# A change to a kernel

A Trainium2 kernel in raw Bass. Each change is traced through the code before it is run; then its result is given, and at the end why.

## The inputs

From the reference program:

~~~python
D_MODEL = 1024
BATCH = 1
SEQ = 256
DEPTH = 2
HEAD_DIM = 64
ROPE_THETA = 500000.0
ROPE_DIM = HEAD_DIM // 4
NORM_EPS = 1e-6
Q_BLOCK = 128
NEG = -1e30
D_FF = 4 * D_MODEL
A_HEADS = 4
A_NOPE = HEAD_DIM - ROPE_DIM
A_VDIM = HEAD_DIM
A_KV_RANK = 128
IDX_HEADS = 4
IDX_DIM = 32
IDX_ROPE = IDX_DIM // 4
DSA_TOPK = 256
B_WIDTH = 256
S5_GROUP = 16
S5_GROUPS = B_WIDTH // S5_GROUP
S5_STATE = 64
S5_DT_MIN = 1e-3
S5_DT_MAX = 1e-1
C_HEADS = 8
C_KV_HEADS = 2
C_GROUP = C_HEADS // C_KV_HEADS
CMP_BLOCK = 32
CMP_STRIDE = 16
SEL_BLOCK = 64
SEL_TOPN = 16
SEL_FORCE = 1e9
WINDOW = 512
D_MIX = A_HEADS * A_VDIM + B_WIDTH + C_HEADS * HEAD_DIM
IN_SIZES = (
    A_HEADS * HEAD_DIM,
    A_KV_RANK,
    ROPE_DIM,
    IDX_HEADS * IDX_DIM,
    IDX_DIM,
    IDX_HEADS,
    B_WIDTH,
    C_HEADS * HEAD_DIM,
    6 * C_KV_HEADS * HEAD_DIM,
    3 * C_HEADS,
)
N_IN = sum(IN_SIZES)
kernel_name = "hybrid_dsa_s5_nsa_parallel_heads"
~~~

The reference program's inputs, by name, type and shape:

~~~text
x: float32 [1, 256, 1024]
positions: int32 [1, 256]
ln1_g: float32 [2, 1024]
w_in: float32 [2, 1024, 2124]
kv_norm_g: float32 [2, 128]
w_uk: float32 [2, 128, 4, 48]
w_uv: float32 [2, 128, 4, 64]
s5_lambda_re: float32 [2, 16, 64]
s5_lambda_im: float32 [2, 16, 64]
s5_log_step: float32 [2, 16]
s5_b_re: float32 [2, 16, 64, 16]
s5_b_im: float32 [2, 16, 64, 16]
s5_c_re: float32 [2, 16, 16, 64]
s5_c_im: float32 [2, 16, 16, 64]
s5_d: float32 [2, 16, 16]
s5_glu_w: float32 [2, 256, 256]
s5_glu_b: float32 [2, 256]
cmp_pos_k: float32 [2, 32, 64]
cmp_pos_v: float32 [2, 32, 64]
cmp_k_w1: float32 [2, 2048, 64]
cmp_k_w2: float32 [2, 64, 64]
cmp_v_w1: float32 [2, 2048, 64]
cmp_v_w2: float32 [2, 64, 64]
gain_a: float32 [2, 256]
gain_b: float32 [2, 256]
gain_c: float32 [2, 512]
w_out: float32 [2, 1024, 1024]
ln2_g: float32 [2, 1024]
w_up: float32 [2, 1024, 4096]
w_down: float32 [2, 4096, 1024]
final_g: float32 [1024]
~~~

## The kernel

This version passes the check below. Parts that the changes do not touch are left out, as marked.

~~~python
from contextlib import ExitStack
import numpy as np
import concourse.bass as bass
from concourse import mybir
F32 = mybir.dt.float32
F32R = mybir.dt.float32r
I32 = mybir.dt.int32
ALU = mybir.AluOpType
ACT = mybir.ActivationFunctionType
AX = mybir.AxisListType
PART = 128
D_MODEL = 1024
SEQ = 256
DEPTH = 2
# ... lines 15 to 19 left out
HD = 64
ROT = HD // 4
HALF = ROT // 2
A_HEADS, A_RANK, A_NOPE = 4, 128, HD - ROT
# ... lines 24 to 29 left out
CQ = 8
NC = SEQ // CQ
C_HEADS, C_KV, C_GRP = 8, 2, 4
# ... lines 33 to 45 left out
O_VS = O_KS + C_KV * HD
O_KW = O_VS + C_KV * HD
O_VW = O_KW + C_KV * HD
O_GT = O_VW + C_KV * HD
N_IN = O_GT + 3 * C_HEADS
RING = 4
PIECE = 1024
TILES = [(O_CQ - 512, 512), (0, O_CQ - 512), (O_CQ, 512), (O_KC, 512), (O_KC + 512, N_IN - O_KC - 512)]
# ... lines 54 to 69 left out
N_B, N_PARAMS = 2, 7
# ... lines 71 to 77 left out
    def __init__(self, sem, per, seed=0):
        self.sem, self.per, self.seed, self.made = sem, per, seed, 0
    def by(self, ins, n=1):
        ins.then_inc(self.sem, n)
        self.made += n
        return ins
    def at(self, layer, k):
        return layer * self.per + (self.seed + k)
class Steps:
    def __init__(self, eng, sem):
        self.eng, self.sem, self.n = eng, sem, 0
    def __call__(self, ins, wait=True):
# ... lines 90 to 93 left out
    def all(self):
        self.eng.wait_ge(self.sem, self.n)
def trunk(nc, x_in, positions, ln1_g, w_in, kv_norm_g, w_uk, w_uv, s5_lambda_re, s5_lambda_im,
# ... lines 97 to 100 left out
    with ctx:
        def sb(name, shape, dt=F32):
            return ctx.enter_context(nc.sbuf_tensor(name, shape, dt))
        def sig(name, per, seed=0):
            return Signal(ctx.enter_context(nc.semaphore(name)), per, seed)
        with ExitStack() as split:
# ... lines 107 to 126 stand in the diff
        x = sb("x", [PART, TT, D_MODEL])
# ... lines 128 to 130 left out
        proj = sb("proj", [PART, TT, N_IN])
# ... lines 132 to 135 left out
        ident = sb("ident", [PART, PART])
# ... lines 137 to 142 stand in the diff
        cadd = sb("cadd", [PART, TT, 16])
        cone = sb("cone", [PART, TT, 16])
        half_neg = sb("half_neg", [PART, 8])
# ... lines 146 to 157 left out
        kvg, glb, s5d = vcol[:, :, 48:49], vcol[:, :, 49:51], vcol[:, :, 51:53]
# ... lines 159 to 163 left out
        ukv = sb("ukv", [PART, 448])
        glw = sb("glw", [PART, 2, S5_W])
        w1 = sb("w1", [PART, 2, 16, HD])
# ... lines 167 to 169 left out
        sp = sb("sp", [PART, 24, PAIRS])
# ... lines 171 to 176 left out
        bd = sb("bd", [PART, 2, PAIRS, 2, 16])
# ... lines 178 to 183 stand in the diff
        uu = sb("uu", [PART, S5_G, NC])
# ... lines 185 to 189 left out
        rg = sb("rg", [PART, 6])
# ... lines 191 to 196 stand in the diff
        cprob = sb("cprob", [PART, 3, SEQ])
# ... lines 198 to 200 left out
        cn = sb("cn", [PART, TT, A_RANK])
        ak = sb("ak", [PART, TT, A_HEADS, HD])
        av = sb("av", [PART, TT, A_HEADS, HD])
        gt = sb("gt", [PART, 3, C_KV * 16])
# ... lines 205 to 210 left out
        pcT = cprob[:, 2, :]
# ... lines 212 to 230 left out
        pb = [ctx.enter_context(nc.psum_tensor(f"pb{i}", [PART, 512], F32)) for i in range(8)]
        x_loaded = [sig(f"x_loaded{b}", 0) for b in range(4)]
        pos_loaded = sig("pos_loaded", 0)
        consts = sig("consts", 0)
        ident_made, freq_set, zeros = sig("ident_made", 0), sig("freq_set", 0), sig("zeros", 0)
        first0, params0 = sig("first0", 0), sig("params0", 0)
# ... lines 237 to 249 left out
        tile_sb = sig("tile_sb", len(TILES))
        prep_b = sig("prep_b", 1)
        prep_w, prep_r, prep_c = sig("prep_w", 1), sig("prep_r", 1), sig("prep_c", 1)
# ... lines 253 to 263 left out
        ct_sb = sig("ct_sb", 1)
# ... lines 265 to 269 left out
        sw_sb = sig("sw_sb", 1)
        xs_ps = sig("xs_ps", 1)
        xs_read = sig("xs_read", 1)
        ez_made = sig("ez_made", 1)
        rk_ps = sig("rk_ps", 1)
        rk_sb = sig("rk_sb", 1)
        rk_out = [sig(f"rk_out{i}", 0) for i in range(DEPTH)]
        tk_in = [sig(f"tk_in{i}", 0) for i in range(DEPTH)]
        ix_roped, a_roped = sig("ix_roped", 1), sig("a_roped", 1)
        q_roped, ks_roped, kw_roped = sig("q_roped", 1), sig("ks_roped", 1), sig("kw_roped", 1)
        cn_made = sig("cn_made", 1)
        cT_ps = sig("cT_ps", 1)
        cT_sb = sig("cT_sb", 1)
# ... lines 283 to 286 left out
        kv_ps = sig("kv_ps", 2)
        kv_sb = sig("kv_sb", 2)
        q_copied = sig("q_copied", 1)
        q_ps, q_sb = sig("q_ps", 2), sig("q_sb", 2)
        cq_ps, cq_sb = sig("cq_ps", 2), sig("cq_sb", 2)
        k_ps, k_sb = sig("k_ps", 2), sig("k_sb", 2)
        kvc_ps, kvc_sb = sig("kvc_ps", 1), sig("kvc_sb", 1)
        ak_ps, ak_sb = sig("ak_ps", 1), sig("ak_sb", 1)
        aq_ps, aq_sb = sig("aq_ps", 1), sig("aq_sb", 1)
# ... lines 296 to 298 left out
        tanh_in = sig("tanh_in", 1)
        tanh_c = sig("tanh_c", 1)
        c2_ps = sig("c2_ps", 1)
        c2_sb = sig("c2_sb", 1)
        cs_ps = sig("cs_ps", 1)
        cs_max = sig("cs_max", 1)
        cs_exp = sig("cs_exp", 1)
        pc_made = sig("pc_made", 1)
        pcT_ps = sig("pcT_ps", 1)
        pcT_sb = sig("pcT_sb", 1)
# ... lines 309 to 330 left out
        glu_th = sig("glu_th", 1)
        b_made = sig("b_made", 1)
        osq = sig("osq", 2)
        st_ps = sig("st_ps", 2)
        c_open = sig("c_open", 1)
        relu_sb = sig("relu_sb", CHUNKS)
        zsq_sb = sig("zsq_sb", CHUNKS)
        zhi_sb = sig("zhi_sb", CHUNKS)
        zlo_sb = sig("zlo_sb", CHUNKS)
# ... lines 340 to 349 left out
        C_PAIRS = C_HEADS
        def load_b(eng, lyr, s):
            for i, bsrc in enumerate((s5_b_re, s5_b_im)):
                eng.dma_start(braw[:, i], bsrc[lyr].rearrange("(j g) p h -> (g p) j h", g=2)).then_inc(s.sem, 16)
# ... lines 354 to 358 left out
        def input_rows(eng, lyr):
            for t in range(TT):
                for q in range(4):
                    eng.dma_start(uc[32 * q + 16 * t:32 * q + 16 * t + 16],
                                  proj[:, t, O_U + 64 * q:O_U + 64 * q + 64]).then_inc(uc_in[lyr].sem, 16)
        def lag_rows(eng, lyr):
            for j in range(2):
                eng.dma_start(rk_hbm[lyr][:, 8 * j:8 * j + 8, :].rearrange("i g n -> g i n"),
                              rk[:, j, :]).then_inc(rk_out[lyr].sem, 16)
            eng.wait_ge(rk_out[lyr].sem, 32)
            for s in range(CQ):
                eng.dma_start(tk[16 * s:16 * s + 16, :, s:CQ, :].rearrange("p g s o -> p g (s o)"),
                              rk_hbm[lyr][:, :, 0:PART - 16 * s]).then_inc(tk_in[lyr].sem, 16)
        def load_params(eng, lyr, s, parts=("rows", "k", "v")):
            loads = []
            def ld(dst, src):
                loads.append(eng.dma_start(dst, src).then_inc(s.sem, 16))
# ... lines 376 to 392 left out
        def out_rows(k):
# ... lines 394 to 400 stand in the diff
            sp.dma_start(pos_i[:], positions.rearrange("o (t p) -> p (o t)", p=PART)).then_inc(pos_loaded.sem, 16)
# ... lines 402 to 414 left out
            for g in range(C_KV):
                sp.dma_start(vrow_b[4:8, :, HD * g:HD * g + HD],
                             gain_c.rearrange("l (g j d) -> g j l d", g=C_KV, d=HD)[g]).then_inc(rows_b.sem, 16)
# ... lines 418 to 678 left out
        def _(act):
# ... lines 680 to 703 left out
            for b in range(4):
                cols = slice(b * SEQ, (b + 1) * SEQ)
# ... lines 706 to 716 left out
            for L in range(DEPTH):
# ... lines 718 to 733 left out
                if L:
# ... lines 735 to 740 stand in the diff
# ... lines 741 to 754 left out
                def c_table(lyr, bank):
                    act.wait_ge(ct_ps.sem, ct_ps.at(lyr, 1))
                    for g in range(2):
                        for i in range(2):
                            m = act.activation(
                                ct[64 * g:64 * g + 64, lyr, i].rearrange("p (a j) h -> p a j h", a=2),
                                pb[bank][64 * g:64 * g + 64, i * SEQ:(i + 1) * SEQ]
                                .rearrange("p (a j g h) -> p g a j h", a=2, j=4, g=2)[:, g], ACT.Copy, scale=1.0 - 2 * i)
                            if (g, i) != (1, 1):
                                step(m, False)
                    ct_sb.by(m)
# ... lines 766 to 795 left out
                def s5_tables():
                    act.wait_ge(sw_ps.sem, sw_ps.at(L, 1))
                    for i, b in enumerate((1, 2, 3, 0)):
                        m = act.activation(w1_zone[:, i * 512:(i + 1) * 512], pb[b][:], ACT.Copy)
                        if i < 3:
                            step(m, False)
                    sw_sb.by(m)
                def q_copy():
                    act.wait_ge(tile_sb.sem, tile_sb.at(L, 3))
                    act.wait_ge(sw_ps.sem, sw_ps.at(L, 1))
                    q_copied.by(act.activation(cqr, proj[:, :, O_CQ:O_CQ + 512], ACT.Copy))
                def q_turned():
                    for i in range(2):
                        act.wait_ge(q_ps.sem, q_ps.at(L, i + 1))
# ... lines 810 to 816 stand in the diff
                def kvc_turned():
                    act.wait_ge(kvc_ps.sem, kvc_ps.at(L, 1))
                    for kv in range(2):
                        for g in range(2):
                            for par in range(2):
                                m = act.activation(
                                    kvc[64 * par:64 * par + 64, kv, g, :],
                                    pb[6][64 * g:64 * g + 64, kv * SEQ + par:(kv + 1) * SEQ:2], ACT.Copy)
                                if (kv, g, par) != (1, 1, 1):
                                    step(m, False)
# ... lines 827 to 839 stand in the diff
                def aq_turned():
                    act.wait_ge(aq_ps.sem, aq_ps.at(L, 1))
                    aq_sb.by(act.activation(aqT.rearrange("p a b -> p (a b)"), pb[4][:], ACT.Copy))
                u_turned()
                if L:
                    s5_tables()
# ... lines 846 to 864 stand in the diff
# ... lines 865 to 870 left out
                D = int(L == 0)
                for p in range(UNITS + 2):
# ... lines 873 to 884 left out
                    if p >= 2:
# ... lines 886 to 889 left out
                        for m in range(2):
                            w = act.activation(pT[:, 2 * (v % 2) + m, :], pb[2 + m][:, 0:384], ACT.Copy)
                            if m == 0:
# ... lines 893 to 929 stand in the diff
                            m = act.activation(y2[:, k * SEQ:(k + 1) * SEQ], pb[7][:, k * SEQ:(k + 1) * SEQ],
                                               ACT.Tanh, scale=0.25, bias=glb[:, L, k:k + 1])
# ... lines 932 to 934 left out
                    if p == 10:
                        act.wait_ge(b_made.sem, b_made.at(L, 1))
                        split(0, 2)
                        act.wait_ge(c_open.sem, c_open.at(L, 1))
                        split(2, 2)
                    if p == 11:
                        act.wait_ge(pv_done.sem, pv_done.at(L, C_PAIRS))
# ... lines 942 to 969 left out
                for c in range(2, CHUNKS):
                    if L < DEPTH - 1 and c == 2:
# ... lines 972 to 977 stand in the diff
                for n in range(down_at(CHUNKS - 1), PIECES):
                    hi(L, n)
            for t in range(TT):
                for half in range(2):
                    act.wait_ge(x_new.sem, x_new.at(DEPTH - 1, 12 + 2 * t + half + 1))
# ... lines 983 to 988 left out
        def _(dve):
# ... lines 990 to 1023 left out
            def turn():
                step.all()
                dve.wait_ge(ident_made.sem, 1)
# ... lines 1027 to 1032 stand in the diff
                        step(dve.tensor_copy(cos_t[:, :, d * n:(d + 1) * n], ang[:, :, a:a + n]))
# ... lines 1034 to 1050 left out
            for L in range(DEPTH):
# ... lines 1052 to 1078 left out
                P = [t.rearrange("p (i n) -> p i n", i=2) for t in (dtmp[:, 4], dtmp[:, 5], proj[:, 0, O_U - 256:O_U + 256],
                                                                   proj[:, 1, O_U - 256:O_U + 256])]
                c2, s2 = (rot[:, i].rearrange("p j c -> p (j c)").unsqueeze(1).to_broadcast([PART, 2, SEQ]) for i in range(2))
# ... lines 1082 to 1088 stand in the diff
                    step.all()
                    dve.wait_ge(xs_read.sem, xs_read.at(L, 1))
                    tt(P[2][:, 0], P[0][:, 0], P[1][:, 1], ALU.add, False)
                    tt(P[2][:, 1], P[0][:, 1], P[1][:, 0], ALU.subtract)
# ... lines 1093 to 1098 stand in the diff
                    for g in range(2):
                        h = slice(64 * g, 64 * g + 64)
# ... lines 1101 to 1105 left out
                    dve.wait_ge(ez_made.sem, ez_made.at(L, 1))
                def s5_lags():
# ... lines 1108 to 1115 left out
                def index_heads():
                    dve.wait_ge(tile_sb.sem, tile_sb.at(L, 1))
# ... lines 1118 to 1129 left out
                def latent_heads():
                    dve.wait_ge(tile_sb.sem, tile_sb.at(L, 2))
# ... lines 1132 to 1136 left out
                    dve.wait_ge(a_roped.sem, a_roped.at(L, 1))
                def latent():
# ... lines 1139 to 1145 left out
                def queries():
# ... lines 1147 to 1150 left out
                def keys(tiles, o, s):
                    dve.wait_ge(tile_sb.sem, tile_sb.at(L, tiles))
                    v = heads_of(proj, o, 2, HD)[:, :, :, 0:ROT]
                    A, B = rope(None, v, 2, rc, rs, HALF)
                    s.by(dve.tensor_tensor(v, A, B, ALU.add))
                    dve.wait_ge(s.sem, s.at(L, 1))
                def index_sum():
# ... lines 1158 to 1164 left out
                                         ALU.mult, ALU.add), t == 1)
# ... lines 1166 to 1171 stand in the diff
                            src = kvc[:, kv, g, :].rearrange("p (n q) -> p q n", q=8)
# ... lines 1173 to 1188 left out
                def a_mask():
# ... lines 1190 to 1193 left out
                def y_cube():
                    dve.wait_ge(y_sq.sem, y_sq.at(L, 1))
                    y_in.by(stt(y2, yt, 1.0, pb[7][:], ALU.add, ALU.mult))
                def y_gelu():
                    dve.wait_ge(y_th.sem, y_th.at(L, 1))
                    y_g.by(stt(yc, y2, 1.0, pb[7][:], ALU.add, ALU.mult))
                def y_half():
                    dve.wait_ge(yk_sb.sem, yk_sb.at(L, 1))
                    yk_half.by(dve.tensor_scalar(yt, yg, 0.25, None, ALU.mult))
                def y_glu():
                    dve.wait_ge(yk_half.sem, yk_half.at(L, 1))
                    dve.wait_ge(glu_th.sem, glu_th.at(L, 1))
# ... lines 1206 to 1212 stand in the diff
                    ts(gt[:, 0, :], gt[:, 0, :], 0.5, None, ALU.mult, wait=False)
                def c_gelu():
# ... lines 1215 to 1217 left out
                    gelu_c.by(dve.tensor_copy(gvr[:].rearrange("p (j g) n -> p j g n", g=2),
                                              gt[:, 1, :].rearrange("p (g n) -> p g n", g=2).unsqueeze(1)
                                              .to_broadcast([PART, 4, 2, 16])))
                def c_keys():
# ... lines 1222 to 1229 stand in the diff
                    for t in range(TT):
# ... lines 1231 to 1234 left out
                def c_probs():
# ... lines 1236 to 1243 left out
                def gates():
# ... lines 1245 to 1247 left out
                def second_weights():
                    if L == 0:
                        dve.wait_ge(params0.sem, 16 * N_PARAMS)
                    for d in range(2):
                        step(dve.tensor_copy(w2d[:, d * HD:(d + 1) * HD], w2[:, 0, :]))
# ... lines 1253 to 1264 stand in the diff
                for n in range(8, 20):
# ... lines 1266 to 1279 stand in the diff
                    if p < UNITS:
# ... lines 1281 to 1378 left out
            dve.wait_ge(x_new.sem, x_new.at(DEPTH, 0))
            scaled(1)
        @block.tensor
        def _(pe):
            pe.nop().then_inc(used.sem, RING)
            pe.wait_ge(ident_made.sem, 1)
            def mm(o, l, r, start, stop):
                return pe.matmul(o, l, r, start=start, stop=stop, skip_group_check=True)
# ... lines 1387 to 1396 left out
            for L in range(DEPTH):
                def ready(n):
                    pe.wait_ge(lo_made.sem, lo_made.at(L, n + 1))
                def transpose_x(k_new, stage):
                    for b in range(4):
# ... lines 1402 to 1409 left out
                        xT_ps.by(m)
# ... lines 1411 to 1417 stand in the diff
                    for q in range(4):
                        n = 4 * i + q
                        ready(n)
                        if i == 0:
                            pe.wait_ge(h_lo_made.sem, h_lo_made.at(L, 2 * q + 2))
                        for kk in range(2):
                            k = 2 * q + kk
                            for t in range(TT):
                                o = pb[4 + 2 * (i % 2) + t][:, 0:w]
                                tok = slice(t * PART, (t + 1) * PART)
                                m = mm3(o, h_hi[:, k, tok], h_lo[:, k, tok], w_hi[:, n % RING, kk * w:(kk + 1) * w],
# ... lines 1429 to 1436 stand in the diff
                    for lyr in range(DEPTH):
                        m = pe.transpose(pb[3][:, lyr * 45:lyr * 45 + 45], vrow_b[:, lyr, :], ident[0:45, 0:45])
                    vec_ps.by(m)
                def c_transposed(lyr):
# ... lines 1441 to 1447 stand in the diff
                    c_transposed(0)
# ... lines 1449 to 1454 left out
                def s5_inputs():
                    pe.wait_ge(prep_w.sem, prep_w.at(L, 1))
                    pe.wait_ge(rel_sb.sem, rel_sb.at(L, I_HEADS))
                    for j in range(PAIRS):
                        if j == 6:
                            pe.wait_ge(u_sb.sem, u_sb.at(L, 1))
                        for i in range(2):
                            b = (1, 2, 3, 0)[j // 2]
                            m = pe.transpose(pb[b][:, (2 * (j % 2) + i) * PART:(2 * (j % 2) + i + 1) * PART],
                                             bp[:, j, i].rearrange("p s h -> p (s h)"), ident[:])
# ... lines 1465 to 1475 stand in the diff
                    pe.wait_ge(prep_c.sem, prep_c.at(L, 1))
                    if L == 0:
                        pe.wait_ge(xs_read.sem, xs_read.at(L, 1))
# ... lines 1479 to 1486 left out
                def cols(t, off):
                    return t[:, :, off:off + PART]
                def turned(bank, a, srcs):
                    for src in srcs:
                        for t in range(TT):
                            m = pe.transpose(bank[:, a:a + PART], src[:, t], ident[:])
                            a += PART
                    return m
# ... lines 1495 to 1500 left out
                def index_scores():
                    pe.wait_ge(ix_sb.sem, ix_sb.at(L, 1))
                    if L == 0:
                        pe.wait_ge(ct_sb.sem, ct_sb.at(0, 1))
                    else:
                        pe.wait_ge(rk_sb.sem, rk_sb.at(L, 1))
# ... lines 1507 to 1512 left out
                def q_turned():
                    pe.wait_ge(sw_sb.sem, sw_sb.at(L, 1))
                    pe.wait_ge(q_roped.sem, q_roped.at(L, 1))
                    for i in range(2):
# ... lines 1517 to 1529 stand in the diff
                    kvc_ps.by(turned(pb[6], 0, [cols(proj, O_KC), cols(proj, O_VC)]))
# ... lines 1531 to 1596 stand in the diff
                                j = 2 * q + l // 2
                                m = mm(row(q, l), ez[:, i, j, l % 2, :], ca[:, j, i], False, i == 1)
                    y_ps.by(m)
                def y_turned():
# ... lines 1601 to 1607 left out
                def glu():
# ... lines 1609 to 1613 left out
# ... lines 1614 to 1619 stand in the diff
                    pe.wait_ge(c2_sb.sem, c2_sb.at(L, 1))
# ... lines 1621 to 1624 left out
# ... lines 1625 to 1649 stand in the diff
                        kind, br, b = pairs[p]
                        if p == 0:
                            pe.wait_ge(q_sb.sem, q_sb.at(L, 2))
                            pe.wait_ge(k_sb.sem, k_sb.at(L, 1))
                        else:
                            pe.wait_ge(s_sb.sem, s_sb.at(L, p))
                        if (kind, br) == ("C", 1):
                            pe.wait_ge(k_sb.sem, k_sb.at(L, 2))
                        if kind == "A":
                            pe.wait_ge(ak_sb.sem, ak_sb.at(L, 1))
                            pe.wait_ge(aq_sb.sem, aq_sb.at(L, 1))
# ... lines 1661 to 1666 left out
                    if 2 <= p < UNITS + 2:
                        v = p - 2
                        pe.wait_ge(pn_sb.sem, pn_sb.at(L, v + 1))
                        if v >= 1:
# ... lines 1671 to 1678 stand in the diff
                                                 pn[:, 2 * (v % 2) + m, c * PART:(c + 1) * PART], ident[:])
                        pT_ps.by(w)
                    if p >= 3:
                        v = p - 3
# ... lines 1683 to 1689 stand in the diff
                            vs = [[proj[:, t, col + HD * m:col + HD * m + HD] for m in range(2)] for t in range(TT)]
# ... lines 1691 to 1792 left out
def kernel(**inputs):
# ... lines 1794 to 1797 left out
    for name in _INS:
        a = np.ascontiguousarray(inputs[name])
        arrays[f"in_{name}"] = a
        args.append(nc.dram_tensor(f"in_{name}", a.shape, mybir.dt.from_np(a.dtype), kind="ExternalInput").ap())
# ... lines 1802 to 1805 left out
~~~

## The check

Each version is built for the chip and then run in the instruction-level simulator with its race detector on. The run must end, and the outputs must be finite and agree with the reference within bounds. A version can fail by a data race, a semaphore race, a deadlock, NaN or inf, wrong values, a read of memory that it has not written, or a refusal by the build. The simulator fills memory that was never written with NaN and refuses most reads of bytes that still belong to an earlier tile.

## Change 1, to the kernel above

~~~diff
--- before.py
+++ after.py
@@ -107,20 +107,18 @@
             h_hi, h_lo, z_hi, z_lo = (split.enter_context(nc.sbuf_tensor(name, shape, F32R)) for name, shape in (
                 ("h_hi", [PART, KB, SEQ]), ("h_lo", [PART, KB, SEQ]),
                 ("z_hi", [PART, 2, 4, SEQ]), ("z_lo", [PART, 2, 4, SEQ])))
-        cT = sb("cT", [PART, SEQ])
-        kvc = sb("kvc", [PART, 2, C_KV, PART])
-        cx = sb("cx", [PART, 2, 16, C_KV, 16])
-        spare = sb("spare", [PART, 5 * SEQ])
+        spare = sb("spare", [PART, 12 * SEQ])
         cqT = sb("cqT", [PART, 4, SEQ])
         w1_zone = sb("w1_zone", [PART, 8 * SEQ])
         a_zone = w1_zone[:, 0:6 * SEQ]
         sw = w1_zone[:].rearrange("p (j i n) -> p j i n", j=PAIRS, i=2)
         akT = a_zone[:, 0:2 * SEQ].rearrange("p (a t) -> p a t", a=2)
         aqT = a_zone[:, 4 * SEQ:6 * SEQ].rearrange("p (a t) -> p a t", a=2)
-        vbd = w1_zone[:, 6 * SEQ:8 * SEQ].rearrange("p (h d) -> p h d", h=C_HEADS)
+        vbd = w1_zone[:, 6 * SEQ:6 * SEQ + 2 * HD].rearrange("p (g d) -> p g d", g=C_KV)
         u_zone = sb("u_zone", [PART, 8 * SEQ])
         cqrT = u_zone[:, 0:4 * SEQ].rearrange("p (a t) -> p a t", a=4)
         ikT, iqT = u_zone[:, 4 * SEQ:5 * SEQ], u_zone[:, 5 * SEQ:6 * SEQ]
+        cT = u_zone[:, 6 * SEQ:7 * SEQ]
         kT = u_zone[:, 4 * SEQ:6 * SEQ].rearrange("p (b t) -> p b t", b=2)
         uc = u_zone[:, 0:512].rearrange("p (s n) -> p s n", s=CQ)
         up_ = u_zone[:, 512:1024].rearrange("p (l m) -> p l m", l=4)
@@ -137,6 +135,7 @@
         inv = sb("inv", [PART, 2])
         cmask = sb("cmask", [PART, 384])
         mask8 = sb("mask8", [PART, 8])
+        mask2 = sb("mask2", [PART, C_KV])
         mhalf = sb("mhalf", [PART, 2])
         mquart = sb("mquart", [PART, 4])
         m16 = sb("m16", [PART, 16])
@@ -178,6 +177,7 @@
         ct = sb("ct", [PART, DEPTH, 2, PAIRS, 16])
         tab_zone = sb("tab_zone", [PART, 8 * SEQ])
         cqr = tab_zone[:, 0:TT * C_HEADS * HD].rearrange("p (t n) -> p t n", t=TT)
+        kvc = tab_zone[:, 6 * SEQ:8 * SEQ].rearrange("p (v g n) -> p v g n", v=2, g=C_KV)
         bp = tab_zone[:].rearrange("p (j i s h) -> p j i s h", j=PAIRS, i=2, s=CQ)
         ca = sb("ca", [PART, PAIRS, 2, CQ, 16])
         tk = sb("tk", [PART, S5_G, CQ, 16])
@@ -191,6 +191,7 @@
         stat = sb("stat", [PART, 16])
         pst = sb("pst", [PART, 20])
         yz = sb("yz", [PART, 2, 512])
+        cx = yz[:].rearrange("p v (q g n) -> p v q g n", q=16, g=C_KV)
         ytok = sb("ytok", [PART, TT, S5_W])
         rk = ytok[:, 0, :].rearrange("p (j n) -> p j n", j=2)
         ptmp = sb("ptmp", [PART, 3, 512])
@@ -394,7 +395,7 @@
             src = {0: pb[4], 1: yg, 2: pb[5], 3: pb[6]}[k // 2]
             return src[:, (k % 2) * SEQ:(k % 2 + 1) * SEQ]
         ctx.enter_context(nc.allow_non_contiguous_dma(reason="vectors of parameters, one element a partition"))
-        RK_BANK = (7, 0)
+        RK_BANK, XS_BANK = (7, 0), (7, 2)
         block = ctx.enter_context(nc.Block())
         @block.sync
         def _(sp):
@@ -735,6 +736,8 @@
                     sums(L, 0, sq_sum.by)
                 for n in range(6, 8):
                     hi(L, n)
+                if L == 0:
+                    step(act.activation(sp[:, 23, :], half_neg[:], ACT.Tanh))
                 def tile_out(i):
                     c0, w = TILES[i]
                     act.wait_ge(used.sem, used.at(L, 4 * i + 4))
@@ -810,7 +813,7 @@
                         q_sb.by(act.activation(cqrT[:, 2 * i:2 * i + 2, :].rearrange("p a b -> p (a b)"), pb[i][:], ACT.Copy))
                 def cq_turned(i):
                     act.wait_ge(cq_ps.sem, cq_ps.at(L, i + 1))
-                    cq_sb.by(act.activation(cqT[:, 2 * i:2 * i + 2, :].rearrange("p a b -> p (a b)"), pb[(4, 7)[i]][:], ACT.Copy))
+                    cq_sb.by(act.activation(cqT[:, 2 * i:2 * i + 2, :].rearrange("p a b -> p (a b)"), pb[(4, 6)[i]][:], ACT.Copy))
                 def k_turned(br):
                     act.wait_ge(k_ps.sem, k_ps.at(L, br + 1))
                     k_sb.by(act.activation(kT[:, br], pb[3][:, br * SEQ:(br + 1) * SEQ], ACT.Copy))
@@ -827,13 +830,13 @@
                     kvc_sb.by(m)
                 def latent_turned():
                     act.wait_ge(cT_ps.sem, cT_ps.at(L, 1))
-                    cT_sb.by(act.activation(cT[:], pb[5][:, 0:SEQ], ACT.Copy, scale=kvg[:, L]))
+                    cT_sb.by(act.activation(cT, pb[3][:, 0:SEQ], ACT.Copy, scale=kvg[:, L]))
                 def a_values():
                     for t in range(TT):
                         act.wait_ge(kv_ps.sem, kv_ps.at(L, t + 1))
-                        step(act.activation(ak[:, t, :, ROT:HD], pb[5 + t][:, 0:192].rearrange("p (h n) -> p h n", h=4),
+                        step(act.activation(ak[:, t, :, ROT:HD], pb[2 + t][:, 0:192].rearrange("p (h n) -> p h n", h=4),
                                             ACT.Copy), False)
-                        kv_sb.by(act.activation(av[:, t], pb[5 + t][:, 192:448].rearrange("p (h d) -> p h d", d=HD), ACT.Copy))
+                        kv_sb.by(act.activation(av[:, t], pb[2 + t][:, 192:448].rearrange("p (h d) -> p h d", d=HD), ACT.Copy))
                 def ak_turned():
                     act.wait_ge(ak_ps.sem, ak_ps.at(L, 1))
                     ak_sb.by(act.activation(akT.rearrange("p a b -> p (a b)"), pb[4][:], ACT.Copy))
@@ -846,19 +849,17 @@
                     q_copy()
                 for n in range(16, 20):
                     hi(L, n)
+                    if L == 0 and n == 17:
+                        s5_tables()
+                        q_copy()
                 tile_out(3)
-                if L:
-                    q_turned()
-                else:
-                    s5_tables()
-                    q_copy()
+                q_turned()
+                latent_turned()
+                kvc_turned()
                 k_turned(0)
                 tile_out(4)
-                if L == 0:
-                    q_turned()
                 act.wait_ge(tile_sb.sem, tile_sb.at(L, 5))
                 gate_in.by(act.activation(gate[:], proj[:, :, O_GT:O_GT + 24], ACT.Tanh, scale=0.5))
-                k_turned(1)
                 def split(first, count):
                     for k in K_ORDER[first:first + count]:
                         m = act.activation(o_sq[:, k, :], out_rows(k), ACT.Square)
@@ -893,37 +894,35 @@
                                 step(w, False)
                         pT_sb.by(w)
                     if p == 0:
-                        kvc_turned()
                         cq_turned(0)
-                        latent_turned()
-                        if L < DEPTH - 1:
-                            c_table(L + 1, 2)
+                        cq_turned(1)
                     if p == 1:
                         a_values()
-                    if p == 2:
-                        cq_turned(1)
+                        k_turned(1)
+                        aq_turned()
                         act.wait_ge(tanh_in.sem, tanh_in.at(L, 1))
                         tanh_c.by(act.activation(gt[:, 2, :], gt[:, 1, :], ACT.Tanh, scale=GELU_A))
+                    if p == 2:
+                        ak_turned()
+                        if L < DEPTH - 1:
+                            c_table(L + 1, 7)
                     if p in (3, 5, 6, 8):
                         hi(L, 20 + (3, 5, 6, 8).index(p))
-                    if p == 4 + D:
+                    if p == 3 + D:
                         act.wait_ge(y_ps.sem, y_ps.at(L, 1))
                         y_sq.by(act.activation(yt, pb[7][:], ACT.Square, scale=0.044715 ** 0.5))
-                    if p == 5 + D:
+                    if p == 4 + D:
                         act.wait_ge(y_in.sem, y_in.at(L, 1))
                         y_th.by(act.activation(y2, y2, ACT.Tanh, scale=GELU_A))
-                    if p == 5:
+                    if p == 4:
                         act.wait_ge(cs_max.sem, cs_max.at(L, 1))
                         cs_exp.by(act.activation(pc2[:], pc2[:], ACT.Exp))
-                        ak_turned()
                     if p == 6:
-                        aq_turned()
+                        act.wait_ge(pcT_ps.sem, pcT_ps.at(L, 1))
+                        pcT_sb.by(act.activation(pcT[:], pb[4][:, 0:SEQ], ACT.Copy))
                     if p == 7 + D:
                         act.wait_ge(yk_ps.sem, yk_ps.at(L, 1))
                         yk_sb.by(act.activation(yg, pb[7][:], ACT.Copy))
-                    if p == 7:
-                        act.wait_ge(pcT_ps.sem, pcT_ps.at(L, 1))
-                        pcT_sb.by(act.activation(pcT[:], pb[4][:, 0:SEQ], ACT.Copy))
                     if p == 8 + D:
                         act.wait_ge(glu_ps.sem, glu_ps.at(L, 1))
                         for k in range(2):
@@ -972,6 +971,7 @@
                         s5_exp(L + 1)
                     if L < DEPTH - 1 and c == 3:
                         s5_trig(L + 1)
+                        step(act.activation(sp[:, 23, :], half_neg[:], ACT.Tanh))
                     for n in range(up_at(c), up_at(c) + 8):
                         hi(L, n)
                     relu(c)
@@ -1027,6 +1027,8 @@
                 step(dve.tensor_reduce(m16[:], ident[:].rearrange("p (g o) -> p o g", g=8), AX.X, ALU.add))
                 dve.wait_ge(zeros.sem, 1)
                 step(dve.memset(inv[:, 1:2], 1.0 / 512))
+                dve.wait_ge(consts.sem, 1)
+                step(dve.tensor_reduce(mask2[:], mask8[:].rearrange("p (b g) -> p g b", g=C_KV), AX.X, ALU.add))
                 dve.wait_ge(trig_rope.sem, 1)
                 for cos_t, sin_t, a, n in ((rc, rs, 0, HALF), (ric, ris, HALF, I_HALF)):
                     for d in range(2):
@@ -1082,7 +1084,7 @@
                 def s5_sums_read():
                     dve.wait_ge(xs_ps.sem, xs_ps.at(L, 1))
                     dve.wait_ge(prep_r.sem, prep_r.at(L, 1))
-                    x2 = pb[7][:].rearrange("p (i n) -> p i n", i=2)
+                    x2 = pb[XS_BANK[L]][:].rearrange("p (i n) -> p i n", i=2)
                     tt(P[0], x2, c2, ALU.mult, False)
                     xs_read.by(dve.tensor_tensor(P[1], x2, s2, ALU.mult))
                 def s5_states():
@@ -1093,6 +1095,8 @@
                     d = dec[:].rearrange("p j c -> p (j c)")
                     for i in range(2):
                         step(dve.tensor_tensor_scan(P[3][:, i], d, P[2][:, i], 0.0, ALU.mult, ALU.add), i == 1)
+                def s5_states_back():
+                    step.all()
                     tt(P[0], P[3], c2, ALU.mult, False)
                     tt(P[1], P[3], s2, ALU.mult)
                     Q = [P[i].rearrange("p i (j c) -> p i j c", j=PAIRS)[:, :, :, 0:NC - 1] for i in range(2)]
@@ -1166,6 +1170,7 @@
                     tt(isc, isc, cmask[:], ALU.add)
                 def compressed_inputs():
                     dve.wait_ge(kvc_sb.sem, kvc_sb.at(L, 1))
+                    dve.wait_ge(prep_c.sem, prep_c.at(L, 1))
                     step(dve.memset(cx[:, :, :, :, N_CMP:16], 0.0), False)
                     for kv in range(2):
                         for g in range(C_KV):
@@ -1206,7 +1211,7 @@
                     b_made.by(stt(yg, y2, 1.0, yt, ALU.add, ALU.mult))
                 def c_open1():
                     dve.wait_ge(c1_ps.sem, c1_ps.at(L, 1))
-                    step(dve.tensor_copy(gt[:, 0, :], pb[4][:, 0:32]))
+                    step(dve.tensor_copy(gt[:, 0, :], pb[5][:, 0:32]))
                     tt(gt[:, 1, :], gt[:, 0, :], gt[:, 0, :], ALU.mult)
                     ts(gt[:, 1, :], gt[:, 1, :], 0.044715, 1.0, ALU.mult, ALU.add)
                     tanh_in.by(dve.tensor_tensor(gt[:, 1, :], gt[:, 1, :], gt[:, 0, :], ALU.mult))
@@ -1222,8 +1227,8 @@
                     dve.wait_ge(c2_ps.sem, c2_ps.at(L, 1))
                     tt(kbd[:], pb[4][:, 0:32].rearrange("p (g n) -> p g n", g=2),
                        mhalf[:].unsqueeze(2).to_broadcast([PART, 2, 16]), ALU.mult, False)
-                    c2_sb.by(dve.tensor_tensor(vbd[:], pb[4][:, HD:2 * HD].unsqueeze(1).to_broadcast([PART, 8, HD]),
-                                               mask8[:].unsqueeze(2).to_broadcast([PART, 8, HD]), ALU.mult))
+                    c2_sb.by(dve.tensor_tensor(vbd, pb[4][:, HD:2 * HD].unsqueeze(1).to_broadcast([PART, C_KV, HD]),
+                                               mask2[:].unsqueeze(2).to_broadcast([PART, C_KV, HD]), ALU.mult))
                 p2 = pc2[:].rearrange("p t h n -> p (t h) n")
                 def c_max():
                     dve.wait_ge(cs_ps.sem, cs_ps.at(L, 1))
@@ -1253,12 +1258,14 @@
                 top = top8_of_rest
                 def keys_s():
                     keys(4, O_KS, ks_roped)
+                def keys_w():
+                    keys(5, O_KW, kw_roped)
                 if L == 0:
-                    behind = {13: (index_sum,), 15: (latent_heads,), 16: (top,), 17: (latent, top),
-                              19: (keys_s, queries, second_weights)}
+                    behind = {13: (index_sum,), 14: (top,), 15: (latent_heads,), 16: (top,), 17: (latent, top), 18: (queries,),
+                              19: (keys_s, second_weights, compressed_inputs)}
                 else:
                     behind = {13: (index_sum,), 14: (top,), 15: (latent_heads, top), 16: (queries,), 17: (latent, top),
-                              19: (keys_s, second_weights)}
+                              19: (keys_s, second_weights, s5_sums_read, s5_states, s5_states_back, compressed_inputs)}
                 if L:
                     s5_lags()
                 index_heads()
@@ -1266,14 +1273,17 @@
                     lo(n)
                     for work in behind.get(n, ()):
                         work()
-                keys(5, O_KW, kw_roped)
                 D = int(L == 0)
-                between = {0: [gates, s5_sums_read, compressed_inputs], 1: [s5_states], 2: [c_open1],
-                           3: [c_gelu, top], 4: [c_keys, top], 5: [c_max, top], 6: [c_probs, top], 7: [top, a_mask],
-                           8: [], 9: [], 10: []}
+                between = {0: [keys_w, gates], 1: [c_open1], 2: [c_gelu], 3: [c_keys, top], 4: [c_max],
+                           5: [c_probs, top], 6: [top], 7: [top, a_mask], 8: [], 9: [], 10: []}
                 if L == 0:
-                    between[2] += [s5_lags, top]
-                for p, work in ((5, y_cube), (6, y_gelu), (8, y_half), (9, y_glu)):
+                    between[0].append(s5_sums_read)
+                    between[1] += [s5_lags, s5_states]
+                    between[2].append(s5_states_back)
+                    between[4].append(top)
+                else:
+                    between[2].append(top)
+                for p, work in ((4, y_cube), (5, y_gelu), (8, y_half), (9, y_glu)):
                     between[p + D].append(work)
                 assert 8 * sum(works.count(top) for works in (*behind.values(), *between.values())) == TOPK
                 for p in range(UNITS + 1):
@@ -1411,7 +1421,7 @@
                         if L == 0 and stage == 0 and b == 0:
                             first_vectors()
                 transpose_x(0, 0)
-                def tile(i, halfway=None):
+                def tile(i, after={}):
                     c0, w = TILES[i]
                     if i >= 2:
                         pe.wait_ge(tile_sb.sem, tile_sb.at(L, i - 1))
@@ -1429,8 +1439,8 @@
                                         w_lo[:, n % RING, kk * w:(kk + 1) * w],
                                         k == 0, k == KB - 1)
                         used.by(m)
-                        if q == 1 and halfway:
-                            halfway()
+                        for work in after.get(q, ()):
+                            work()
                 tile(0)
                 if L == 0:
                     pe.wait_ge(rows_b.sem, 16 * 9)
@@ -1441,7 +1451,7 @@
                     pe.wait_ge(craw_in.sem, craw_in.at(lyr, 64))
                     for i in range(2):
                         for a in range(2):
-                            m = pe.transpose(pb[1 + lyr][:, (2 * i + a) * PART:(2 * i + a + 1) * PART],
+                            m = pe.transpose(pb[(1, 7)[lyr]][:, (2 * i + a) * PART:(2 * i + a + 1) * PART],
                                              craw[:, i, a].rearrange("p d s -> p (d s)"), ident[:])
                     ct_ps.by(m)
                 if L == 0:
@@ -1465,11 +1475,12 @@
                     sw_ps.by(m)
                 def s5_sums():
                     pe.wait_ge(sw_sb.sem, sw_sb.at(L, 1))
-                    pe.wait_ge(tile_sb.sem, tile_sb.at(L, 4))
+                    if L == 0:
+                        pe.wait_ge(tile_sb.sem, tile_sb.at(L, 4))
                     for i in range(2):
                         for j in range(PAIRS):
                             for g in range(2):
-                                m = mm(pb[7][64 * g:64 * g + 64, i * SEQ + j * NC:i * SEQ + (j + 1) * NC],
+                                m = mm(pb[XS_BANK[L]][64 * g:64 * g + 64, i * SEQ + j * NC:i * SEQ + (j + 1) * NC],
                                        sw[:, j, i, 64 * g:64 * g + 64], uu[:, 2 * j + g, :], (i, j) == (0, 0), True)
                     xs_ps.by(m)
                 def s5_kernel():
@@ -1517,13 +1528,14 @@
                         q_ps.by(turned(pb[i], 0, [cols(cqr, 2 * i * PART), cols(cqr, (2 * i + 1) * PART)]))
                 def cq_turned(i):
                     q_copied_to = O_CQ + 2 * i * PART
-                    cq_ps.by(turned(pb[(4, 7)[i]], 0, [cols(proj, q_copied_to), cols(proj, q_copied_to + PART)]))
+                    cq_ps.by(turned(pb[(4, 6)[i]], 0, [cols(proj, q_copied_to), cols(proj, q_copied_to + PART)]))
                 def ks_turned():
-                    pe.wait_ge(sw_sb.sem, sw_sb.at(L, 1))
+                    pe.wait_ge(cT_sb.sem, cT_sb.at(L, 1))
                     pe.wait_ge(ks_roped.sem, ks_roped.at(L, 1))
                     k_ps.by(turned(pb[3], 0, [cols(proj, O_KS)]))
                 def kw_turned():
                     pe.wait_ge(kw_roped.sem, kw_roped.at(L, 1))
+                    pe.wait_ge(kv_sb.sem, kv_sb.at(L, 2))
                     k_ps.by(turned(pb[3], SEQ, [cols(proj, O_KW)]))
                 def kvc_turned():
                     pe.wait_ge(tile_sb.sem, tile_sb.at(L, 4))
@@ -1531,66 +1543,68 @@
                 def cq_first():
                     pe.wait_ge(tile_sb.sem, tile_sb.at(L, 5))
                     cq_turned(0)
-                def cq_second():
-                    if L == 0:
-                        pe.wait_ge(rk_sb.sem, rk_sb.at(L, 1))
-                    pe.wait_ge(xs_read.sem, xs_read.at(L, 1))
+                    pe.wait_ge(kvc_sb.sem, kvc_sb.at(L, 1))
                     cq_turned(1)
                 def latent_turned():
-                    pe.wait_ge(tile_sb.sem, tile_sb.at(L, 5))
+                    pe.wait_ge(sw_sb.sem, sw_sb.at(L, 1))
                     pe.wait_ge(cn_made.sem, cn_made.at(L, 1))
-                    cT_ps.by(turned(pb[5], 0, [cn]))
+                    cT_ps.by(turned(pb[3], 0, [cn]))
                 def next_c():
+                    pe.wait_ge(rk_sb.sem, rk_sb.at(L, 1))
                     c_transposed(L + 1)
                 def a_rows():
                     if L == 0:
                         pe.wait_ge(params0.sem, 16 * N_PARAMS)
-                    pe.wait_ge(cT_sb.sem, cT_sb.at(L, 1))
-                    pe.wait_ge(kvc_sb.sem, kvc_sb.at(L, 1))
+                    else:
+                        pe.wait_ge(xs_read.sem, xs_read.at(L, 1))
+                    pe.wait_ge(k_sb.sem, k_sb.at(L, 1))
                     for t in range(TT):
-                        kv_ps.by(mm(pb[5 + t][:, 0:448], cT[:, t * PART:(t + 1) * PART], ukv[:], True, True))
+                        kv_ps.by(mm(pb[2 + t][:, 0:448], cT[:, t * PART:(t + 1) * PART], ukv[:], True, True))
                 def ak_turned():
-                    pe.wait_ge(cs_max.sem, cs_max.at(L, 1))
+                    pe.wait_ge(aq_sb.sem, aq_sb.at(L, 1))
                     pe.wait_ge(kv_sb.sem, kv_sb.at(L, 2))
-                    pe.wait_ge(a_roped.sem, a_roped.at(L, 1))
                     akf = ak[:].rearrange("p t h d -> p t (h d)")
                     ak_ps.by(turned(pb[4], 0, [cols(akf, 0), cols(akf, PART)]))
                 def aq_turned():
-                    pe.wait_ge(ak_sb.sem, ak_sb.at(L, 1))
+                    pe.wait_ge(cq_sb.sem, cq_sb.at(L, 1))
+                    pe.wait_ge(a_roped.sem, a_roped.at(L, 1))
                     aq_ps.by(turned(pb[4], 0, [cols(proj, 0), cols(proj, PART)]))
                 if L:
                     s5_kernel()
                 tile(1)
                 index_turned()
-                tile(2, index_scores)
+                tile(2, {1: (index_scores,)})
                 u_transposed()
                 if L:
                     s5_inputs()
-                tile(3)
-                if L:
-                    q_turned()
+                    tile(3, {3: (s5_sums,)})
+                    tile(4, {0: (q_turned, latent_turned), 1: (kvc_turned, ks_turned)})
                 else:
-                    s5_inputs()
-                tile(4, ks_turned)
-                if L == 0:
-                    q_turned()
+                    tile(3, {1: (s5_inputs,)})
+                    tile(4, {0: (q_turned, latent_turned), 1: (kvc_turned, ks_turned, s5_sums)})
                 def c_first():
                     pe.wait_ge(cx_made.sem, cx_made.at(L, 1))
-                    pe.wait_ge(cq_sb.sem, cq_sb.at(L, 1))
+                    pe.wait_ge(tile_sb.sem, tile_sb.at(L, 5))
+                    if L == 0:
+                        pe.wait_ge(params0.sem, 16 * N_PARAMS)
                     for q in range(16):
                         for kv in range(2):
-                            m = mm(pb[4][HD * kv:HD * kv + HD, 0:32], w1[:, kv, q, :],
+                            m = mm(pb[5][HD * kv:HD * kv + HD, 0:32], w1[:, kv, q, :],
                                    cx[:, kv, q].rearrange("p g n -> p (g n)"), q == 0, q == 15)
                     c1_ps.by(m)
-                def s5_out():
+                def row(q, l):
+                    return pb[7][32 * q:32 * q + 32].rearrange("p (s l o) -> p l s o", s=CQ, l=4)[:, l]
+                def s5_near():
                     pe.wait_ge(tk_in[L].sem, 16 * CQ)
-                    pe.wait_ge(ez_made.sem, ez_made.at(L, 1))
-                    pe.wait_ge(cq_sb.sem, cq_sb.at(L, 2))
-                    def row(q, l):
-                        return pb[7][32 * q:32 * q + 32].rearrange("p (s l o) -> p l s o", s=CQ, l=4)[:, l]
+                    if L < DEPTH - 1:
+                        pe.wait_ge(ct_sb.sem, ct_sb.at(L + 1, 1))
+                    else:
+                        pe.wait_ge(tile_sb.sem, tile_sb.at(L, 4))
                     for l in range(4):
                         for q in range(4):
                             mm(row(q, l), uu[:, 4 * q + l, :], tk[:, 4 * q + l], l == 0, False)
+                def s5_far():
+                    pe.wait_ge(ez_made.sem, ez_made.at(L, 1))
                     for l in range(4):
                         for i in range(2):
                             for q in range(4):
@@ -1614,6 +1628,7 @@
                     glu_ps.by(m)
                 def c_second():
                     pe.wait_ge(gelu_c.sem, gelu_c.at(L, 1))
+                    pe.wait_ge(ak_sb.sem, ak_sb.at(L, 1))
                     mm(pb[4][:, 0:32], w2d[:], gt[:, 1, :], True, True)
                     c2_ps.by(mm(pb[4][:, HD:2 * HD], gvr[:].rearrange("p h n -> p (h n)"), w2[:, 1, :], False, True))
                 def c_scores():
@@ -1625,25 +1640,24 @@
                     cs_ps.by(m)
                 def c_transpose():
                     pe.wait_ge(pc_made.sem, pc_made.at(L, 1))
-                    pe.wait_ge(aq_sb.sem, aq_sb.at(L, 1))
                     for t in range(TT):
                         m = pe.transpose(pb[4][:, t * PART:(t + 1) * PART], pc[:, t].rearrange("p h n -> p (h n)"),
                                          ident[:])
                     pcT_ps.by(m)
                 def c_values():
                     pe.wait_ge(pcT_sb.sem, pcT_sb.at(L, 1))
-                    for b in range(4):
+                    for b in (0, 2, 1, 3):
+                        d = slice(32 * b, 32 * b + 32)
                         m = mm(pb[5 + b // 2][:, (b % 2) * SEQ:(b % 2 + 1) * SEQ],
-                               vbd[:, 2 * b:2 * b + 2, :].rearrange("p h d -> p (h d)"), pcT[:], False, b < 3)
+                               vbd[d].rearrange("p g d -> p (g d)"), pcT[d], False, b < 3)
                     c_open.by(m)
-                between = {0: [s5_sums, kvc_turned, cq_first, latent_turned, kw_turned], 1: [a_rows, c_first], 2: [cq_second],
-                           3: [c_second], 4: [c_scores], 5: [ak_turned], 6: [aq_turned], 7: [c_transpose],
-                           8: [c_values], 9: []}
+                between = {0: [c_first, cq_first], 1: [a_rows, kw_turned, aq_turned], 2: [ak_turned],
+                           3: [c_second], 4: [c_scores], 6: [c_transpose], 7: [c_values], 8: [], 9: []}
                 if L == 0:
-                    between[0].append(next_c)
                     between[1].append(s5_kernel)
+                    between[2].append(next_c)
                 D = int(L == 0)
-                for p, work in ((3, s5_out), (7, y_turned), (8, glu)):
+                for p, work in ((2, s5_near), (3, s5_far), (7, y_turned), (8, glu)):
                     between[p + D].append(work)
                 for p in range(UNITS + 3):
                     if p < UNITS:
@@ -1671,8 +1685,6 @@
                             pe.wait_ge(pT_sb.sem, pT_sb.at(L, v))
                         else:
                             pe.wait_ge(k_sb.sem, k_sb.at(L, 2))
-                            if L < DEPTH - 1:
-                                pe.wait_ge(ct_sb.sem, ct_sb.at(L + 1, 1))
                         for m in range(2):
                             for c in range(3):
                                 w = pe.transpose(pb[2 + m][:, c * PART:(c + 1) * PART],
@@ -1683,7 +1695,9 @@
                         kind, br, b = pairs[v]
                         pe.wait_ge(pT_sb.sem, pT_sb.at(L, v + 1))
                         if v == 0:
-                            pe.wait_ge(kv_sb.sem, kv_sb.at(L, 2))
+                            pe.wait_ge(tanh_in.sem, tanh_in.at(L, 1))
+                        if v == C_PAIRS // 2:
+                            pe.wait_ge(cq_sb.sem, cq_sb.at(L, 2))
                         if kind == "C":
                             o = pb[5 + b // 2][:, (b % 2) * SEQ:(b % 2 + 1) * SEQ]
                             col = (O_VS, O_VW)[br]
~~~

### Trace

1. Hunks in order.
- Storage: `cT` moves to `u_zone[6*SEQ:7*SEQ]`, `kvc` to `tab_zone[6*SEQ:8*SEQ]`, `cx` to `yz`. `spare` grows to 12*SEQ, `vbd` shrinks to two groups, and `mask2` is new.
- Banks: `XS_BANK=(7,2)`, next-layer `ct` in bank 7, `cq` second half in 6, `cT` in 3, `kv` in 2 and 3, `c1` in 5.
- ScalarE: dummy Tanh into `sp[:,23,:]`; `s5_tables`, `latent_turned`, `kvc_turned`, `k_turned(1)`, `aq_turned`, `ak_turned`, `c_table` and the y and pcT steps move.
- VectorE: `mask2` reduce; `s5_states` split; `compressed_inputs` waits `prep_c`; `behind` and `between` rearranged.
- TensorE: `tile(i, after)`, moved turns, `s5_out` split into near and far, `c_values` over 32-partition slices, changed waits.

2. Space. The removed tensors hold `cT` 256, `kvc` 2*2*128 = 512 and `cx` 2*16*2*16 = 1024 floats, which is 7*SEQ. With the old 5*SEQ that makes 12*SEQ, exactly the new `spare`. Only `mask2` is added, 8 bytes of payload per partition.

3. Does `mask2` select the right heads? `gvr` is laid out `(j g) n`, so head h = 2j+g. `"p (b g) -> p g b"` on 8 columns gives b=4, g=2, and the sum is one where some head 2b+g owns the partition. Slice b covers partitions 32b..32b+31, heads 2b and 2b+1. The two 64-column halves of `vbd[d]` therefore carry the old nonzero rows; the dropped rows were zeros. `vbd[d]` is [32,128] and `pcT[d]` is [32,256], both starting at 32b, legal row-tile starts. `mask8` is read after `consts.sem` reaches 1; its writer is left out.

4. Can those four matmuls collide? The Trainium skill's PSUM page says that different row tiles may not write one bank together. The order `(0, 2, 1, 3)` uses banks 5, 6, 5, 6 with row tiles 0, 64, 32, 96. Bank neighbours are separated by one instruction, which is not a wait. Matmuls do start and complete in queue order on this engine, but overlap of b=0 and b=1 is not excluded on silicon. Whether the check models row-tile overlap is unknown; this stays a residual risk.

5. `kvc` over `bp` (2048 floats, all of `tab_zone`). `cqr` takes 0:1024, `kvc` 1536:2048, disjoint. The last TensorE read of `bp` shown is `s5_inputs`, ending in `sw_ps`; ScalarE runs `s5_tables`, which waits `sw_ps`, before `kvc_turned`. The next-layer writer of `bp` is left out.

6. `cx` over `yz`. `compressed_inputs` adds `prep_c.at(L, 1)` before its memset. The reader, `c_first`, is in `between[0]`; the y steps start only after `y_ps`, from `s5_far` at p=3 or later on the same TensorE queue. Matmul completion in order covers that read.

7. Bank 3: `latent_turned` waits `sw_sb`; `ks_turned` waits `cT_sb`; `a_rows` waits `k_sb` 1; `kw_turned` waits `kv_sb` 2; the first `pT` waits `k_sb` 2. Bank 2: at L=0, `sw_sb` precedes `a_rows`; at L=1, `xs_read` is waited. The chain is complete.

8. Bank 4: `cq_first` waits `tile_sb` 5, `aq_turned` waits `cq_sb` 1, `ak_turned` waits `aq_sb`, `c_second` waits `ak_sb`, `c_scores` follows `c2_sb`. `c_transpose` loses its `aq_sb` wait, but `ak_turned` already carried it.

9. Bank 5: `c_first` waits `tile_sb` 5; VectorE copies `pb[5]` in `c_open1` and then raises `tanh_in`; unit v=0 waits `tanh_in`. Bank 6: `kvc_turned` waits `tile_sb` 4, `cq_turned(1)` waits `kvc_sb`, v=4 waits `cq_sb` 2. That wait fits pairs 0 to 3 using bank 5 only.

10. Bank 7, L=0: `s5_sums` waits `tile_sb` 4, `s5_kernel` follows `xs_read`, `next_c` waits `rk_sb`, `s5_near` waits `ct_sb(L+1)`. At L=1 `s5_near` waits `tile_sb` 4. All ordered.

11. Deadlock near tile 3 at L=0? `s5_inputs` runs after q=1, when `used` already covers n=13. `hi(17)` needs that slot only, then `s5_tables` waits `sw_ps`. Weights 14 and 15 were made before. `q_copy` follows, then `hi(18)`, and VectorE `queries` is behind n=18. Tile 4's `q_turned` after n=16 waits for `q_roped`; slots 16 to 19 need only tile 3 used. No cycle.

12. Tile 4, q=1: `ks_turned` waits `ks_roped`, first item behind n=19, which needs `tile_sb` 4. ScalarE runs `tile_out(3)`, `q_turned`, `latent_turned`, `kvc_turned`, then `k_turned(0)`. `compressed_inputs` is after `keys_s` and waits `kvc_sb`, issued earlier. At L=1, `xs_ps` was issued after tile 3. It advances.

13. Loop p=1: TensorE `a_rows`, `kw_turned`, `aq_turned` match ScalarE `a_values`, `k_turned(1)`, `aq_turned`. `tanh_in` comes from VectorE `between[1]`, fed by `c_first` in `between[0]`. A ("C",1) pair at p=1 would wait for `k_sb` 2 before `kw_turned` if scores precede `between`; the `pairs` list is left out, so no cycle is shown.

14. `c_values` moves from p=8 to p=7. It uses start False, and v=4, the first bank 6 unit, falls at p=7. If `between[7]` ran before that unit's start, its result would be erased. The line that calls `between` and the start flags are left out; nothing printed establishes that order.

15. `top` count, L=0: three behind (14, 16, 17), four listed (3, 5, 6, 7), one appended at 4, giving 8. L=1: three, four, one appended at 2, again 8. The old count was also 8, so the assertion holds.

16. State across the split: P[0] and P[1] live in `dtmp`, P[2] and P[3] in `proj`. At L=0 `s5_lags` now lies between `s5_sums_read` and `s5_states`; its body is left out. P[3] survives `c_gelu`, which uses `gt` and `gvr` in the printed lines. At L=1 `latent` at 17 precedes the overwrite of `proj` columns at 19.

17. The dummy Tanh reads eight columns of `half_neg` into eight of `sp`, matching shapes. Other users of slot 23 are not printed.

18. Weighing: no printed line gives a race, a cycle or a wrong index. The riskiest new access is `c_first` in bank 5, closed by v=0's `pe.wait_ge(tanh_in.sem, tanh_in.at(L, 1))`. The place of `c_values` against v=4, which would give wrong values, is the main remaining doubt. The forecast is a pass.

Verdict before the run: it passes the check (chance of passing: 62 in 100).

### Result

The version failed with a data race.

~~~text
PsumBankConflict: PSUM bank conflict (core 0): PE WRITE(pb5) and the earlier PE WRITE(pb5) both use PSUM bank 5, partitions 0-31, and nothing orders them: the earlier instruction is PE instruction #565 and engine PE is only synchronized with PE instructions through #550. PSUM collision: two Tensor Engine matmuls from different row tiles (stationary operands at SBUF partitions 0 and 32, tiling mode 32x128) write the same PSUM bank quadrant (partitions 0-127 and 0-127) without ordering. The PE array runs different row tiles of one tiling mode concurrently; on trn2 this is NRT error 1004 (PSUM_COLLISION) at 4 or more fp32 columns per matmul and silently wrong sums at 1-2 columns.
Prior Instruction I-4408 :  PE Matmult wait:S[pcT_sb]>=1 out=[dt.float32@pb5_set:[[512, 128], [1, 256]]] in=[dt.float32@cprob_set+512:[[768, 32], [1, 256]], dt.float32@w1_zone_set+1536:[[2048, 32], [1, 128]]] start_tensor_calc=False stop_tensor_calc=True tile_size=(32, 128) tile_position=(0, 0) 
Current Instruction I-4410 :  PE Matmult out=[dt.float32@pb5_set+256:[[512, 128], [1, 256]]] in=[dt.float32@cprob_set+25088:[[768, 32], [1, 256]], dt.float32@w1_zone_set+67072:[[2048, 32], [1, 128]]] start_tensor_calc=False stop_tensor_calc=True tile_size=(32, 128) tile_position=(32, 0) 
~~~

## Trying a fix

Step 4 found it: the prior write I-4408 is `b=0`, row tile 0, and the current I-4410 is `b=1`, row tile 32, both into `pb5`, unordered by the order `(0, 2, 1, 3)`. A repair needs a completion wait before `b=1`; that also covers `b=2` and `b=3` in `pb6`.

~~~diff
--- before.py
+++ after.py
@@ -335,4 +335,5 @@
         st_ps = sig("st_ps", 2)
         c_open = sig("c_open", 1)
+        c_half = sig("c_half", 2)
         relu_sb = sig("relu_sb", CHUNKS)
         zsq_sb = sig("zsq_sb", CHUNKS)
@@ -1648,7 +1649,11 @@
                     pe.wait_ge(pcT_sb.sem, pcT_sb.at(L, 1))
                     for b in (0, 2, 1, 3):
+                        if b == 1:
+                            pe.wait_ge(c_half.sem, c_half.at(L, 2))
                         d = slice(32 * b, 32 * b + 32)
                         m = mm(pb[5 + b // 2][:, (b % 2) * SEQ:(b % 2 + 1) * SEQ],
                                vbd[d].rearrange("p g d -> p (g d)"), pcT[d], False, b < 3)
+                        if b in (0, 2):
+                            c_half.by(m)
                     c_open.by(m)
                 between = {0: [c_first, cq_first], 1: [a_rows, kw_turned, aq_turned], 2: [ak_turned],
~~~

`b=0` and `b=2` each raise `c_half` on completion, and the wait for two a layer stands before `b=1` and `b=3`, so each bank holds one row tile at a time. The wait counts only earlier matmuls of the same queue, so it cannot deadlock. One more semaphore is used, the total being partly left out. The place of `c_values` at p=7 against v=4 may still give wrong values; a pass is likelier than not. Chance of passing: 77 in 100.

The patched version passed the check.

The run confirms that the wait on `c_half` orders the four matmuls well enough for the check, and that the values hold with `c_values` at p=7; it was not run on a chip. The patch cures the fault. A wait is not the only repair: the full-height contraction of the earlier version needs none. The count of two also holds `b=1` behind `b=2`, which writes the other bank, an order that the rule does not ask for. The extra semaphore fitted.

## Why change 1 failed

The deciding rule is on the Trainium skill's PSUM page: matmuls from different row tiles of one tiling mode must not write one bank and quadrant together, and software must order them, even where their columns are disjoint.

Before the change, `vbd[:, 2 * b:2 * b + 2, :]` and `pcT[:]` spanned all 128 partitions, so every b used the same full-height row tile, and queue order was enough. The fault is real on a chip too: the page records the collision as measured there.

The trace in hindsight. Step 4 reached the exact place and then let it go: having noted that the separating instruction "is not a wait", it still filed the matter as "a residual risk" because "Whether the check models row-tile overlap is unknown". The rule that it cited was enough to forecast a failure. The tensor engine page adds that tiles on different row groups overlap, with starts about 4 ns apart; completion in queue order does not prevent that. The missing wait was visible in `for b in (0, 2, 1, 3):`, whose body held a slice and one `mm` call.

Step 18's "no printed line gives a race" contradicts step 4, and it was wrong to name `c_first` in bank 5 the riskiest new access: that was `c_values`, whose lines are printed.

Step 14's doubt, `c_values` at p=7 against unit v=4, was no fault that the check found: the patched version keeps `7: [c_values]`.

To carry over. When matmuls contract over fewer than 128 partitions, list the row tile, bank and quadrants of each output, and look for a completion wait or an explicit drain between any two writes from different row tiles of one tiling mode that share a bank and quadrant. Queue order or one matmul in between is not such a wait.
